# A change to a kernel

A Trainium2 kernel in Tile for eight cores. Each change is traced through the code before it is run; then its result is given, and at the end why.

## The inputs

From the reference program:

~~~python
D_MODEL = 4096
BATCH = 1
SEQ = 256
DEPTH = 1
CHUNK = 64
PLE_DIM = 256
N_Q_HEADS = 32
N_KV_HEADS = 4
GROUP = N_Q_HEADS // N_KV_HEADS
HEAD_DIM = 64
D_ATTN = N_Q_HEADS * HEAD_DIM
D_KV = N_KV_HEADS * HEAD_DIM
WINDOW = 128
WINDOW_CHUNKS = WINDOW // CHUNK
D_CONV = D_MODEL // 2
CONV_WIDTH = 31
N_BRANCHES = 2
RMS_EPS = 1e-6
LN_EPS = 1e-5
D_IN = 3 * D_CONV + 2 * D_ATTN + 2 * D_KV
kernel_name = "hybrid_conformer_conv_swa_sink_block"
_drawn_inputs = setup_float32
def setup_float32(seed: int = 0) -> dict:
    key = jax.random.key(0)
    ks = jax.random.split(key, 19)
    def nrm(k, shape, scale):
        return jax.random.normal(k, shape, jnp.float32) * scale
    return {
        "x": nrm(ks[0], (BATCH, SEQ, D_MODEL), 1.0),
        "p": nrm(ks[1], (DEPTH, BATCH, SEQ, PLE_DIM), 1.0),
        "w_in": nrm(ks[2], (DEPTH, D_MODEL, D_IN), D_MODEL ** -0.5),
        "b_in": nrm(ks[3], (DEPTH, D_IN), 0.02),
        "conv_w": nrm(ks[4], (DEPTH, CONV_WIDTH, D_CONV), CONV_WIDTH ** -0.5),
        "conv_b": nrm(ks[5], (DEPTH, D_CONV), 0.02),
        "conv_ln_g": 1.0 + nrm(ks[6], (DEPTH, D_CONV), 0.02),
        "conv_ln_b": nrm(ks[7], (DEPTH, D_CONV), 0.02),
        "attn_sinks": nrm(ks[8], (DEPTH, N_Q_HEADS), 1.0),
        "w_conv_out": nrm(ks[9], (DEPTH, D_CONV, D_MODEL), D_CONV ** -0.5),
        "w_attn_out": nrm(ks[10], (DEPTH, D_ATTN, D_MODEL), D_ATTN ** -0.5),
        "w_merge": nrm(ks[11], (DEPTH, D_MODEL, N_BRANCHES * D_MODEL), D_MODEL ** -0.5),
        "b_merge": nrm(ks[12], (DEPTH, N_BRANCHES * D_MODEL), 0.02),
        "w_out": nrm(ks[13], (DEPTH, D_MODEL, D_MODEL), D_MODEL ** -0.5),
        "pre_norm_g": 1.0 + nrm(ks[14], (DEPTH, D_MODEL), 0.02),
        "post_norm_g": 1.0 + nrm(ks[15], (DEPTH, D_MODEL), 0.02),
        "w_ple": nrm(ks[16], (DEPTH, PLE_DIM, D_MODEL), PLE_DIM ** -0.5),
        "w_ple_gate": nrm(ks[17], (DEPTH, D_MODEL, D_MODEL), D_MODEL ** -0.5),
        "ple_norm_g": 1.0 + nrm(ks[18], (DEPTH, D_MODEL), 0.02),
    }
def setup_float32(seed=0):
    import zlib
    import numpy as np
    out = dict(_drawn_inputs(seed))
    spreads = {}
    factors = {'conv_ln_g': 15.259,
     'conv_ln_b': 15.903,
     'attn_sinks': 36.86,
     'b_merge': 8.0,
     'pre_norm_g': 2.871,
     'post_norm_g': 14.498,
     'ple_norm_g': 67.256,
     'b_in': 3.68,
     'conv_b': 6.01}
    for name, (base, spread) in spreads.items():
        noise = np.random.default_rng([zlib.crc32(name.encode()), seed]).standard_normal(out[name].shape)
        drawn = base * np.exp(spread * noise) if base else spread * noise
        out[name] = __import__('jax').numpy.asarray(drawn.astype(out[name].dtype))
    for name, factor in factors.items():
        out[name] = (out[name] * factor).astype(out[name].dtype)
    return out
def setup_inputs():
    return {k: jnp.asarray(v).astype(jnp.bfloat16) for k, v in setup_float32(0).items()}
~~~

## The kernel

This version passes the check below.

~~~python
from concourse import mybir
import concourse.bass as bass
from concourse.masks import make_identity
BF = mybir.dt.bfloat16
F32 = mybir.dt.float32
ALU = mybir.AluOpType
ACTF = mybir.ActivationFunctionType
AX = mybir.AxisListType
C8 = ("core_a", "core_b", "hbm")
def input_shard_spec():
    return {
        "conv_w": (None, None, C8),
        "conv_b": (None, C8),
        "conv_ln_g": (None, C8),
        "conv_ln_b": (None, C8),
        "attn_sinks": (None, C8),
        "w_conv_out": (None, None, C8),
        "w_attn_out": (None, None, C8),
        "w_out": (None, None, C8),
        "post_norm_g": (None, C8),
        "w_ple": (None, None, C8),
        "w_ple_gate": (None, None, C8),
        "ple_norm_g": (None, C8),
    }
def kernel(tc, ins, outs):
    with tc.manual_schedule():
        build(tc, ins, outs)
def build(tc, ins, outs):
    nc = tc.nc
    out = outs[0]
    x_in, w_in = ins["x"][0], ins["w_in"][0]
    b_in, w_merge, b_merge = ins["b_in"][0], ins["w_merge"][0], ins["b_merge"][0]
    V, S, P, T = nc.vector, nc.scalar, nc.gpsimd, nc.tensor
    with tc.sbuf_pool(name="cst", bufs=1) as cst, tc.sbuf_pool(name="wp", bufs=8) as wp, \
            tc.sbuf_pool(name="tp", bufs=4) as tp, tc.psum_pool(name="pa", bufs=5) as pa, \
            tc.psum_pool(name="pm", bufs=3) as pm:
        def const(shape, dt, name, tag=""):
            return cst.tile(shape, dt, name=name, tag=tag or name)
        def tmp(shape=(128, 512), dt=F32, name="t", tag="tmp"):
            return tp.tile(list(shape), dt, name=name, tag=tag)
        def acc():
            return pa.tile([128, 512], F32, name="acc", tag="acc")
        def misc(shape=(128, 512), dt=F32):
            return pm.tile(list(shape), dt, name="misc", tag="misc")
        sem_of = {}
        def collective(shared):
            return tc.collective(replica_groups=[list(range(8))], shared_outs=[t[:] for t in shared],
                                 sems=len(shared))
        def bcast_on(cc, dst, src, pat="R p f -> S p R f", sem=None):
            sem = sem_of[id(dst)] if sem is None else sem
            inc = cc.remote_dma_broadcast_einops(dst[:], src[:], remote_sem=sem, repeat=pat)
            cc.wait_inc(sem, inc, acquire=[dst[:]])
        def run(n, body, hooks):
            for i in range(n):
                for f in hooks.get(i, ()):
                    f()
                body(i)
        ld = nc.sync.dma_start
        weight_loads = []
        def ldw(out, in_):
            d = ld(out=out, in_=in_)
            weight_loads.append(d.ins)
            if len(weight_loads) > 4:
                tc.add_manual_dep(d.ins, weight_loads[-5].name,
                                  mybir.DependencyInfo(mybir.DependencyClass.Sync, mybir.DependencyReason.DATA),
                                  reason="bound the queued weight traffic")
        xtag = ["tm00", "tm01", "tm10", "tm11"]
        xt, wA = [None] * 4, [None] * 8
        def load_x(c, eng=nc.sync):
            xt[c] = const([128, 2, 512], BF, f"xt{c}", xtag[c])
            eng.dma_start(out=xt[c][:], in_=x_in[:, 512 * c:512 * c + 512].rearrange("(h p) n -> p h n", p=128))
        def load_wA(c):
            wA[c] = wp.tile([128, 4, 3, 256], BF, name="wA", tag="w")
            for g in range(3):
                ldw(out=wA[c][:, :, g, :],
                   in_=w_in[512 * c:512 * c + 512, bass.ds(pid * 256 + 2048 * g, 256)].rearrange(
                       "(k p) n -> p k n", p=128))
        pg_row = const([18, 128], BF, "pg_row")
        load_x(0, nc.scalar)
        S.dma_start(out=pg_row[0:16, :], in_=ins["pre_norm_g"][0][0:2048].rearrange("(k c) -> k c", c=128))
        pid = nc.partition_id()
        xw = const([128, 2, 256], BF, "xw")
        ld(out=xw[:], in_=x_in[:, bass.ds(pid * 256 + 2048, 256)].rearrange("(h p) n -> p h n", p=128))
        ld(out=pg_row[16:18, :], in_=ins["pre_norm_g"][0][bass.ds(pid * 256 + 2048, 256)].rearrange(
            "(k c) -> k c", c=128))
        load_wA(0)
        sums_y, sums_e = ([const([128, 9, 1], F32, f"sums_{n}{h}") for h in range(2)] for n in "ye")
        for t in (*sums_y, *sums_e):
            V.memset(t[:, 8, :], 4096e-6)
        g_st = const([128, 8, 4], F32, "g_st")
        g_conv = const([128, 8, 2, 256], BF, "g_conv", "r8a")
        g_attn = const([128, 8, 2, 256], BF, "g_attn", "r8b")
        g_m = [const([128, 8, 4, 128], BF, f"g_m{h}", f"gm{h}") for h in range(2)]
        xlo = const([128, 16, 256], BF, "xlo", "x0")
        xhi = const([128, 8, 2, 256], BF, "xhi", "x1")
        g_sx = const([128, 8, 2], F32, "g_sx")
        g_kv = const([128, 8, 128], BF, "g_kv")
        def xg(kt):
            return xlo[:, kt, :] if kt < 16 else xhi[:, (kt - 16) // 2, kt % 2, :]
        g_ys = [sums_y[h][:, 0:8, :] for h in range(2)]
        gx = [const([128, 2, 8, 2, 128], BF, f"g_x1{h}") for h in range(2)]
        g_x1 = [[gx[h][:, q] for q in range(2)] for h in range(2)]
        shared = [xhi, g_sx, g_kv, g_st, g_conv, g_attn, *g_m, *g_ys, *g_x1[0], *g_x1[1]]
        with collective(shared) as cc:
            sem_of.update({id(t): s for t, s in zip(shared, cc.sems)})
            def bcast(dst, src, pat="R p f -> S p R f", cc=cc):
                bcast_on(cc, dst, src, pat)
            ident = const([128, 128], BF, "ident")
            make_identity(nc, ident[:])
            ones = const([128, 128], BF, "ones")
            V.memset(ones[:], 1.0)
            ones1 = const([128, 1], F32, "ones1")
            V.memset(ones1[:], 1.0)
            mhalf = const([128, 4], F32, "mhalf")
            V.memset(mhalf[:], -0.5)
            u = const([128, 2, 288], F32, "u", "s0")
            V.memset(u[:, :, 0:30], 0.0)
            mask = const([128, 128], F32, "mask")
            V.memset(mask[:], 0.0)
            V.memset(mask[0:64, 64:128], -1e30)
            pg_ps = misc([128, 18], BF)
            T.transpose(pg_ps[:], pg_row[:], ident[0:18, 0:18])
            pg = const([128, 18], F32, "pg")
            V.tensor_copy(pg[:], pg_ps[:])
            pxw = misc([128, 2, 256], BF)
            for k in range(2):
                for h in range(2):
                    T.transpose(pxw[:, k, 128 * h:128 * h + 128], xw[:, h, 128 * k:128 * k + 128], ident[:])
            vr = const([80, 128], BF, "vr")
            for g in range(4):
                P.dma_start(out=vr[2 * g:2 * g + 2, :],
                            in_=b_in[bass.ds(pid * 256 + 2048 * g, 256)].rearrange("(j c) -> j c", c=128))
            kvo = (pid >> 1) * 64
            for g in range(2):
                P.dma_start(out=vr[8:9, 64 * g:64 * g + 64], in_=b_in[bass.ds(kvo + 8192 + 256 * g, 64)].unsqueeze(0))
            P.dma_start(out=vr[9:11, :], in_=b_in[bass.ds(pid * 256 + 8704, 256)].rearrange("(j c) -> j c", c=128))
            P.dma_start(out=vr[11:73, :], in_=ins["conv_w"][0].rearrange("t (j c) -> (t j) c", c=128))
            for i, nm in enumerate(("conv_b", "conv_ln_g", "conv_ln_b")):
                P.dma_start(out=vr[73 + 2 * i:75 + 2 * i, :], in_=ins[nm][0].rearrange("(j c) -> j c", c=128))
            sink = const([128, 4], BF, "sink")
            P.dma_start(out=sink[:], in_=ins["attn_sinks"][0].partition_broadcast(128))
            ssq = const([128, 2, 4], F32, "ssq")
            accA = [acc() for _ in range(3)]
            def transposes_x(c):
                px = misc([128, 4, 256], BF)
                for k in range(4):
                    for h in range(2):
                        T.transpose(px[:, k, 128 * h:128 * h + 128], xt[c][:, h, 128 * k:128 * k + 128], ident[:])
                for k in range(4):
                    kt = 4 * c + k
                    V.tensor_scalar(xlo[:, kt, :], px[:, k, :], pg[:, kt:kt + 1], None, ALU.mult)
                for h in range(2):
                    junk = tmp((128, 512), BF, "junk", "junk")
                    S.activation(junk[:], xt[c][:, h, :], ACTF.Square, accum_out=ssq[:, h, c:c + 1])
            vc = const([128, 80], F32, "vc")
            vch = const([128, 80], F32, "vch")
            def vectors():
                vr_ps = misc([128, 80], BF)
                T.transpose(vr_ps[:, 0:79], vr[0:79, :], ident[0:79, 0:79])
                V.tensor_copy(vc[:, 0:79], vr_ps[:, 0:79])
                V.tensor_scalar(vch[:, 0:73], vc[:, 0:73], 0.5, None, ALU.mult)
            def mmA(c, k, g):
                kt = 4 * c + k
                for j in range(2):
                    T.matmul(accA[g][:, 256 * j:256 * j + 256], wA[c][:, k, g, 128 * j:128 * j + 128],
                             xg(kt), start=(kt == 0 and j == 0), stop=(kt == 31),
                             skip_group_check=True)
            xgK = wp.tile([128, 32, 128], BF, name="xgK", tag="w")
            own = (pid & 1) * 128
            def own_tokens(half):
                src = xlo[:] if half == 0 else xhi[:].rearrange("p r k t -> p (r k) t")
                V.tensor_copy(xgK[:, 16 * half:16 * half + 16, :], src[:, :, bass.ds(own, 128)])
            xws = const([128, 2, 256], BF, "xws")
            sxw = const([128, 2], F32, "sxw")
            def send_xw():
                for k in range(2):
                    V.tensor_scalar(xws[:, k, :], pxw[:, k, :], pg[:, 16 + k:17 + k], None, ALU.mult)
                bcast(xhi, xws, "R p k t -> S p R k t")
                for h in range(2):
                    junk = tmp((128, 256), BF, "junk", "junk")
                    S.activation(junk[:], xw[:, h, :], ACTF.Square, accum_out=sxw[:, h:h + 1])
                bcast(g_sx, sxw)
            def rsq(dst, src, scale, eps, n):
                t = tmp((128, n), F32, "rs", "sm")
                V.tensor_scalar(t[:], src, scale, eps, ALU.mult, ALU.add)
                P.tensor_tensor(dst, t[:], mhalf[:, 0:n], ALU.pow)
            def rsq4096(dst, parts):
                t = tmp((128, 1), F32, "rs", "sm")
                V.tensor_reduce(t[:], parts, AX.X, ALU.add)
                P.tensor_tensor(dst, t[:], mhalf[:, 0:1], ALU.pow)
            def rows(cols, n):
                hi = tmp((128, n), BF, "hi", "smb")
                V.tensor_copy(hi[:], cols)
                lo = tmp((128, n), F32, "lo", "sm")
                V.tensor_tensor(lo[:], cols, hi[:], ALU.subtract)
                ps = misc()
                for i in range(n):
                    d = tmp((128, 2, 128), BF, "dg", "dg")
                    V.tensor_scalar(d[:, 0, :], ident[:], cols[:, i:i + 1], None, ALU.mult)
                    V.tensor_scalar(d[:, 1, :], ident[:], lo[:, i:i + 1], None, ALU.mult)
                    T.matmul(ps[:, 128 * i:128 * i + 128], ones[:], d[:, 0, :], start=True, stop=False)
                    T.matmul(ps[:, 128 * i:128 * i + 128], ones[:], d[:, 1, :], start=False, stop=True)
                return ps
            rst = const([128, 2], F32, "rst")
            rbc = const([128, 256], F32, "rbc")
            rbc2 = rbc[:].unsqueeze(1).to_broadcast([128, 2, 256])
            def v2(ap):
                return ap.rearrange("p (j t) -> p j t", j=2)
            hg = const([128, 512], F32, "hg", "s1")
            def rstd():
                ss2 = const([128, 2], F32, "ss2")
                V.tensor_reduce(ss2[:], ssq[:], AX.X, ALU.add)
                ss3 = const([128, 2], F32, "ss3")
                V.tensor_reduce(ss3[:], g_sx[:].rearrange("p r h -> p h r"), AX.X, ALU.add)
                V.tensor_tensor(ss2[:], ss2[:], ss3[:], ALU.add)
                rsq(rst[:], ss2[:], 1.0 / 4096, 1e-6, 2)
            def rstd_rows():
                rps = rows(rst[:], 2)
                S.copy(rbc[:], rps[:, 0:256])
            transposes_x(0)
            load_x(1)
            for c in range(8):
                if c < 7:
                    load_wA(c + 1)
                if c < 2:
                    load_x(c + 2)
                if c < 2:
                    order = [(k, g) for g in range(3) for k in range(4)]
                else:
                    order = [(k, g) for k in range(4) for g in range(3)]
                for i, (k, g) in enumerate(order):
                    if i == 4 and c < 3:
                        transposes_x(c + 1)
                        if c == 0:
                            send_xw()
                    if i == 0 and c == 7:
                        vectors()
                    if i == 8 and c == 7:
                        rstd_rows()
                    mmA(c, k, g)
                if c == 4:
                    own_tokens(0)
                    own_tokens(1)
                    rstd()
            def glu():
                za, zb, zg = tmp(), tmp(), tmp()
                V.tensor_tensor(v2(zb[:]), v2(accA[1][:]), rbc2, ALU.mult)
                V.tensor_tensor(v2(za[:]), v2(accA[0][:]), rbc2, ALU.mult)
                V.tensor_tensor(v2(zg[:]), v2(accA[2][:]), rbc2, ALU.mult)
                tb = tmp()
                for j in range(2):
                    sl = slice(256 * j, 256 * j + 256)
                    S.activation(tb[:, sl], zb[:, sl], ACTF.Tanh, scale=0.5, bias=vch[:, 2 + j:3 + j])
                    V.tensor_scalar(za[:, sl], za[:, sl], vc[:, j:j + 1], None, ALU.add)
                    V.scalar_tensor_tensor(u[:, j, 30:286], tb[:, sl], 1.0, za[:, sl], ALU.add, ALU.mult)
                for j in range(2):
                    sl = slice(256 * j, 256 * j + 256)
                    S.activation(hg[:, sl], zg[:, sl], ACTF.Tanh, scale=0.5, bias=vch[:, 4 + j:5 + j])
                    S.activation(zg[:, sl], zg[:, sl], ACTF.Identity, bias=vc[:, 4 + j:5 + j])
                conv_taps(0, 2)
                V.scalar_tensor_tensor(hg[:], hg[:], 1.0, zg[:], ALU.add, ALU.mult)
                conv_taps(2, 6)
            sel = const([64, 128], BF, "sel")
            V.tensor_copy(sel[:, 0:64], ident[0:64, 0:64])
            V.tensor_copy(sel[:, 64:128], ident[0:64, 0:64])
            qT = const([128, 2, 256], BF, "qT")
            kvT = const([128, 256], BF, "kvT")
            kT = const([128, 256], BF, "kT")
            vb = const([128, 3, 64], BF, "vb")
            pT = [const([128, 2, 2, 128], BF, f"pT{e}") for e in range(2)]
            pbs = [None, None]
            def attn_evac():
                zk = tmp()
                V.tensor_tensor(zk[:, 0:128], accK[:, 0:128], rbc[:, bass.ds(own, 128)], ALU.mult)
                kvh = const([128, 128], BF, "kvh")
                S.activation(kvh[:], zk[:, 0:128], ACTF.Identity, bias=vc[:, 8:9])
                bcast(g_kv, kvh)
                zq = tmp()
                V.tensor_tensor(v2(zq[:]), v2(accQ[:]), rbc2, ALU.mult)
                for j in range(2):
                    S.activation(qT[:, j, :], zq[:, 256 * j:256 * j + 256], ACTF.Identity, bias=vc[:, 6 + j:7 + j])
            def attn_kv():
                V.tensor_copy(kvT[:].rearrange("p (r t) -> p r t", r=2), g_kv[:, bass.ds(pid & 6, 2), :])
                k2p = misc([128, 256])
                T.matmul(k2p[:], sel[:], kvT[0:64, :], start=True, stop=True)
                S.copy(kT[:], k2p[:])
                vp = misc([128, 3, 128], BF)
                for i in range(3):
                    T.transpose(vp[:, i, :], kvT[:, 64 * i:64 * i + 128], ident[:])
                V.tensor_copy(vb[:], vp[:, :, 64:128])
            sc = {}
            def attn_scores():
                sps = []
                for e in range(2):
                    sp = misc([128, 2, 2, 128])
                    pe = slice(64 * e, 64 * e + 64)
                    for pr in range(2):
                        T.matmul(sp[:, 0, pr, :], qT[pe, pr, 0:128], kT[pe, 0:128], start=True, stop=True)
                        for hc in range(2):
                            T.matmul(sp[64 * hc:64 * hc + 64, 1, pr, :], qT[pe, pr, 128 + 64 * hc:192 + 64 * hc],
                                     kT[pe, 64 + 64 * hc:192 + 64 * hc], start=True, stop=True)
                    sps.append(sp)
                mx = const([128, 2, 2, 2], F32, "mx")
                ss = [tmp((128, 2, 128), F32, "ss", "tmp") for _ in range(2)]
                for e in range(2):
                    V.tensor_tensor(ss[e][:], sps[e][:, 0], mask[:].unsqueeze(1).to_broadcast([128, 2, 128]), ALU.add)
                    V.tensor_reduce(mx[:, e, 1, :], sps[e][:, 1], AX.X, ALU.max)
                    V.tensor_reduce(mx[:, e, 0, :], ss[e][:], AX.X, ALU.max)
                sk = const([128, 2, 2, 2], F32, "sk")
                for e in range(2):
                    V.tensor_copy(sk[:, e], sink[:].rearrange("p (r e) -> p e r", e=2)[:, e:e + 1, :].to_broadcast(
                        [128, 2, 2]))
                def flat(t):
                    return t[:].rearrange("p e q r -> p (e q r)")
                m, nm, sd, se, den = (const([128, 2, 2, 2], F32, f"sm_{n}") for n in ("m", "nm", "sd", "se", "den"))
                V.scalar_tensor_tensor(flat(m), flat(mx), 0.125, flat(sk), ALU.mult, ALU.max)
                V.tensor_scalar(flat(nm), flat(m), -1.0, None, ALU.mult)
                V.tensor_tensor(flat(sd), flat(sk), flat(m), ALU.subtract)
                S.activation(flat(se), flat(sd), ACTF.Exp)
                pes = []
                for e in range(2):
                    pe_ = tmp((128, 2, 2, 128), F32, "pe", "tmp")
                    for qt in range(2):
                        for pr in range(2):
                            S.activation(pe_[:, qt, pr, :], ss[e][:, pr, :] if qt == 0 else sps[e][:, 1, pr, :],
                                         ACTF.Exp, scale=0.125, bias=nm[:, e, qt, pr:pr + 1],
                                         accum_out=den[:, e, qt, pr:pr + 1])
                    pes.append(pe_)
                sc.update(den=den, se=se, pes=pes, flat=flat)
            def attn_probs():
                den, se, pes, flat = (sc[n] for n in ("den", "se", "pes", "flat"))
                rd = const([128, 2, 2, 2], F32, "sm_rd")
                V.tensor_tensor(flat(rd), flat(den), flat(se), ALU.add)
                V.reciprocal(flat(rd), flat(rd))
                for e in range(2):
                    pb = const([128, 2, 2, 128], BF, f"pb{e}")
                    V.tensor_tensor(pb[:].rearrange("p q r k -> p (q r) k"), pes[e][:].rearrange("p q r k -> p (q r) k"),
                                    rd[:, e].rearrange("p q r -> p (q r)").unsqueeze(2).to_broadcast([128, 4, 128]),
                                    ALU.mult)
                    pbs[e] = pb
            def attn_pT(e):
                tps = misc([128, 2, 2, 128], BF)
                for qt in range(2):
                    for pr in range(2):
                        T.transpose(tps[:, qt, pr, :], pbs[e][:, qt, pr, :], ident[:])
                S.copy(pT[e][:], tps[:])
            ga = const([128, 512], F32, "ga")
            def attn_gate():
                zz = tmp()
                V.tensor_tensor(v2(zz[:]), v2(accG[:]), rbc2, ALU.mult)
                for j in range(2):
                    sl = slice(256 * j, 256 * j + 256)
                    S.activation(ga[:, sl], zz[:, sl], ACTF.Tanh, scale=0.5, bias=vch[:, 9 + j:10 + j])
                    S.activation(zz[:, sl], zz[:, sl], ACTF.Identity, scale=0.5, bias=vch[:, 9 + j:10 + j])
                conv_taps(14, 16)
                V.scalar_tensor_tensor(ga[:], ga[:], 1.0, zz[:], ALU.add, ALU.mult)
            def attn_pv():
                op = misc([128, 2, 256])
                for e in range(2):
                    pe = slice(64 * e, 64 * e + 64)
                    for pr in range(2):
                        T.matmul(op[pe, pr, 0:128], vb[:, 0, :], pT[e][:, 0, pr, :], start=True, stop=True)
                        for hc in range(2):
                            T.matmul(op[pe, pr, 128 + 64 * hc:192 + 64 * hc], vb[:, 1 + hc, :],
                                     pT[e][:, 1, pr, 64 * hc:64 * hc + 64], start=True, stop=True)
                ato = const([128, 2, 256], BF, "ato")
                V.tensor_tensor(ato[:].rearrange("p j t -> p (j t)"), op[:].rearrange("p j t -> p (j t)"), ga[:],
                                ALU.mult)
                bcast(g_attn, ato, "R p j t -> S p R j t")
            yc = [const([128, 256], F32, f"yc{j}") for j in range(2)]
            def conv_taps(lo, hi):
                for t in range(lo, hi):
                    for j in range(2):
                        if t == 0:
                            V.tensor_scalar(yc[j][:], u[:, j, 0:256], vch[:, 11 + j:12 + j], vc[:, 73 + j:74 + j],
                                            ALU.mult, ALU.add)
                        else:
                            V.scalar_tensor_tensor(yc[j][:], u[:, j, t:t + 256], vch[:, 11 + 2 * t + j:12 + 2 * t + j],
                                                   yc[j][:], ALU.mult, ALU.add)
            ysq = [const([128, 256], F32, f"ysq{j}") for j in range(2)]
            ysum = [const([128, 256], F32, f"ysum{s}") for s in range(2)]
            def conv_squares():
                P.tensor_tensor(ysum[0][:], yc[0][:], yc[1][:], ALU.add)
                for j in range(2):
                    S.activation(ysq[j][:], yc[j][:], ACTF.Square)
                V.tensor_tensor(ysum[1][:], ysq[0][:], ysq[1][:], ALU.add)
            ab = const([128, 4], F32, "ab")
            def conv_stats():
                stp = misc([128, 4])
                for h in range(2):
                    for s in range(2):
                        T.matmul(stp[:, 2 * s + h:2 * s + h + 1], ysum[s][:, 128 * h:128 * h + 128], ones1[:],
                                 start=True, stop=True)
                st = const([128, 4], F32, "st")
                V.tensor_copy(st[:], stp[:])
                bcast(g_st, st)
                st4 = const([128, 4], F32, "st4")
                V.tensor_reduce(st4[:], g_st[:].rearrange("p r f -> p f r"), AX.X, ALU.add)
                mu = const([128, 2], F32, "mu")
                V.tensor_scalar(mu[:], st4[:, 0:2], 1.0 / 2048, None, ALU.mult)
                mu2 = const([128, 2], F32, "mu2")
                V.tensor_tensor(mu2[:], mu[:], mu[:], ALU.mult)
                var = const([128, 2], F32, "var")
                V.scalar_tensor_tensor(var[:], st4[:, 2:4], 1.0 / 2048, mu2[:], ALU.mult, ALU.subtract)
                V.tensor_scalar(var[:], var[:], 0.0, None, ALU.max)
                rsq(ab[:, 0:2], var[:], 1.0, 1e-5, 2)
                V.scalar_tensor_tensor(ab[:, 2:4], mu[:], -1.0, ab[:, 0:2], ALU.mult, ALU.mult)
            def conv_out():
                abps = rows(ab[:], 4)
                cvo = const([128, 2, 256], BF, "cvo")
                t1, yn, th = ([const([128, 256], F32, f"cn{j}{i}") for j in range(2)] for i in range(3))
                for j in range(2):
                    V.tensor_tensor(t1[j][:], yc[j][:], abps[:, 0:256], ALU.mult)
                for j in range(2):
                    V.tensor_tensor(t1[j][:], t1[j][:], abps[:, 256:512], ALU.add)
                    S.activation(yn[j][:], t1[j][:], ACTF.Identity, scale=vc[:, 75 + j:76 + j],
                                 bias=vc[:, 77 + j:78 + j])
                    S.activation(th[j][:], yn[j][:], ACTF.Tanh, scale=0.5)
                for j in range(2):
                    V.scalar_tensor_tensor(th[j][:], th[j][:], 1.0, yn[j][:], ALU.add, ALU.mult)
                    V.scalar_tensor_tensor(cvo[:, j, :], th[j][:], 0.25, hg[:, 256 * j:256 * j + 256],
                                           ALU.mult, ALU.mult)
                bcast(g_conv, cvo, "R p j t -> S p R j t")
            accQ = acc()
            accK = acc()
            wB = [None] * 8
            def load_wB(c):
                wB[c] = wp.tile([128, 4, 384], BF, name="wB", tag="w")
                rs = slice(512 * c, 512 * c + 512)
                ldw(out=wB[c][:, :, 0:256],
                    in_=w_in[rs, bass.ds(pid * 256 + 6144, 256)].rearrange("(k p) n -> p k n", p=128))
                for g in range(2):
                    ld(out=wB[c][:, :, 256 + 64 * g:320 + 64 * g],
                       in_=w_in[rs, bass.ds(kvo + 8192 + 256 * g, 64)].rearrange("(k p) n -> p k n", p=128))
            def b1(kt):
                if kt % 4 == 0:
                    load_wB(kt // 4)
                w, k = wB[kt // 4], kt % 4
                for j in range(2):
                    T.matmul(accQ[:, 256 * j:256 * j + 256], w[:, k, 128 * j:128 * j + 128], xg(kt),
                             start=(kt == 0 and j == 0), stop=(kt == 31), skip_group_check=True)
                T.matmul(accK[:, 0:128], w[:, k, 256:384], xgK[:, kt, :], start=(kt == 0), stop=(kt == 31))
            run(32, b1, {0: [glu]})
            attn_evac()
            conv_taps(6, 13)
            accG = acc()
            wG = [None] * 4
            def b2(kt):
                c, k = kt // 8, kt % 8
                if k == 0:
                    wG[c] = wp.tile([128, 8, 256], BF, name="wG", tag="w")
                    for q in range(2):
                        ldw(out=wG[c][:, 4 * q:4 * q + 4, :],
                            in_=w_in[1024 * c + 512 * q:1024 * c + 512 * q + 512,
                                     bass.ds(pid * 256 + 8704, 256)].rearrange("(k p) n -> p k n", p=128))
                for j in range(2):
                    T.matmul(accG[:, 256 * j:256 * j + 256], wG[c][:, k, 128 * j:128 * j + 128], xg(kt),
                             start=(kt == 0 and j == 0), stop=(kt == 31), skip_group_check=True)
            run(32, b2, {30: [attn_kv]})
            conv_taps(13, 14)
            attn_gate()
            def softmax():
                attn_scores()
                conv_taps(16, 20)
                attn_probs()
                conv_taps(20, 27)
            bm = [const([128, 512], BF, f"bm{g}") for g in range(2)]
            accM = [[acc() for _ in range(2)] for _ in range(2)]
            wM = [None] * 8
            def stage_c(kt):
                c, k = kt // 4, kt % 4
                if k == 0:
                    wM[c] = wp.tile([128, 4, 2, 512], BF, name="wM", tag="w")
                    for q in range(2):
                        for g in range(2):
                            ldw(wM[c][:, 2 * q:2 * q + 2, g, :],
                                w_merge[512 * c + 256 * q:512 * c + 256 * q + 256,
                                        bass.ds(pid * 512 + 4096 * g, 512)].rearrange("(k p) n -> p k n", p=128))
                if kt in (20, 24):
                    g = (kt - 20) // 4
                    ld(out=bm[g][:], in_=b_merge[bass.ds(pid * 512 + 4096 * g, 512)].partition_broadcast(128))
                for h in range(2):
                    for g in range(2):
                        T.matmul(accM[h][g][:], xg(kt)[:, 128 * h:128 * h + 128], wM[c][:, k, g, :],
                                 start=(kt == 0), stop=(kt == 31))
            run(32, stage_c, {2: [softmax], 11: [lambda: attn_pT(0), lambda: attn_pT(1)],
                              14: [attn_pv, lambda: conv_taps(27, 31), conv_squares],
                              20: [conv_stats], 26: [conv_out]})
            tm = [[const([128, 512], F32, f"tm{h}{g}") for g in range(2)] for h in range(2)]
            for h in range(2):
                for g in (1, 0):
                    pre = tmp()
                    V.scalar_tensor_tensor(pre[:], accM[h][g][:], rst[:, h:h + 1], bm[g][:], ALU.mult, ALU.add)
                    S.activation(tm[h][g][:], pre[:], ACTF.Tanh, scale=0.5)
            def load8(src, n, tile):
                tiles = []
                for c in range(n):
                    wt = tile(c)
                    for q in range(4):
                        ldw(wt[:, 2 * q:2 * q + 2, :],
                            src[1024 * c + 256 * q:1024 * c + 256 * q + 256, :].rearrange("(k p) n -> p k n", p=128))
                    tiles.append(wt)
                return tiles
            def ring(c):
                return wp.tile([128, 8, 512], BF, name="wD", tag="w")
            wao = load8(ins["w_attn_out"][0], 2, ring)
            wco = load8(ins["w_conv_out"][0], 2, ring)
            pog = const([128, 512], BF, "pog")
            ld(out=pog[:], in_=ins["post_norm_g"][0].partition_broadcast(128))
            xo = const([128, 2, 512], BF, "xo")
            ld(out=xo[:], in_=x_in[:, bass.ds(pid * 512, 512)].rearrange("(h p) n -> p h n", p=128))
            plg = const([128, 512], BF, "plg")
            ld(out=plg[:], in_=ins["ple_norm_g"][0].partition_broadcast(128))
            pt = const([128, 2, 256], BF, "pt")
            ld(out=pt[:], in_=ins["p"][0, 0].rearrange("(h p) n -> p h n", p=128))
            wpl = const([128, 2, 512], BF, "wpl")
            ld(out=wpl[:], in_=ins["w_ple"][0].rearrange("(k p) n -> p k n", p=128))
            wo = load8(ins["w_out"][0], 4, ring)
            wgx = [const([128, 8, 512], BF, f"wgx{c}", f"x{c}") for c in range(2)]
            wg = load8(ins["w_ple_gate"][0], 4, lambda c: ring(c) if c < 2 else wgx[c - 2])
            mbs = [None, None]
            def m_transposes(h):
                mp = misc([128, 4, 128], BF)
                for j in range(4):
                    T.transpose(mp[:, j, :], mbs[h][:, 128 * j:128 * j + 128], ident[:])
                ms = const([128, 4, 128], BF, f"ms{h}")
                S.activation(ms[:], mp[:], ACTF.Copy, scale=0.5)
                bcast(g_m[h], ms, "R p j t -> S p R j t")
            for h in range(2):
                aA = acc()
                hs = slice(128 * h, 128 * h + 128)
                def d1(kt):
                    T.matmul(aA[:], g_attn[:, kt // 2, kt % 2, hs], wao[kt // 8][:, kt % 8, :],
                             start=(kt == 0), stop=(kt == 15))
                run(16, d1, {8: [lambda: m_transposes(0)]} if h == 1 else {})
                t2 = tmp()
                V.scalar_tensor_tensor(t2[:], tm[h][1][:], 1.0, aA[:], ALU.add, ALU.mult)
                aC = acc()
                for kt in range(16):
                    T.matmul(aC[:], g_conv[:, kt // 2, kt % 2, hs], wco[kt // 8][:, kt % 8, :],
                             start=(kt == 0), stop=(kt == 15))
                t1 = tmp()
                V.scalar_tensor_tensor(t1[:], tm[h][0][:], 1.0, aC[:], ALU.add, ALU.mult)
                mbs[h] = tmp((128, 512), BF, "mb", "junk")
                V.tensor_tensor(mbs[h][:], t1[:], t2[:], ALU.add)
            x1 = [None, None]
            aY = [None, None]
            def stage_e(h, hooks):
                aY[h] = acc()
                def e1(kt):
                    T.matmul(aY[h][:], g_m[h][:, kt // 4, kt % 4, :], wo[kt // 8][:, kt % 8, :],
                             start=(kt == 0), stop=(kt == 31))
                run(32, e1, hooks)
            stage_e(0, {8: [lambda: m_transposes(1)]})
            xbs = [None, None]
            for g in (pog, plg):
                P.tensor_scalar(g[:], g[:], 64.0, None, ALU.mult)
            yrs = [None, None]
            ygs = [None, None]
            def x1_norm(h):
                ys = const([128, 1], F32, f"ys{h}")
                junk = tmp((128, 512), BF, "junk", "junk")
                S.activation(junk[:], aY[h][:], ACTF.Square, accum_out=ys[:])
                bcast_on(cc, g_ys[h], ys)
                yg = tmp()
                V.tensor_tensor(yg[:], aY[h][:], pog[:], ALU.mult)
                yr = const([128, 1], F32, f"yr{h}")
                rsq4096(yr[:], sums_y[h][:].rearrange("p r o -> p (r o)"))
                xb = tmp((128, 512), BF, "xb", "junk")
                for q in range(2):
                    sl = slice(256 * q, 256 * q + 256)
                    V.scalar_tensor_tensor(xb[:, sl], yg[:, sl], yr[:], xo[:, h, sl], ALU.mult, ALU.add)
                xbs[h], yrs[h], ygs[h] = xb, yr, yg
            def x1_send(h):
                for q in range(2):
                    xps = misc([128, 2, 128], BF)
                    for j in range(2):
                        T.transpose(xps[:, j, :], xbs[h][:, 256 * q + 128 * j:256 * q + 128 * j + 128], ident[:])
                    xs = const([128, 2, 128], BF, f"xs{h}{q}")
                    S.copy(xs[:], xps[:])
                    bcast_on(cc, g_x1[h][q], xs, "R p j t -> S p R j t")
                x1[h] = const([128, 512], F32, f"x1f{h}", f"s{h}")
                V.scalar_tensor_tensor(x1[h][:], ygs[h][:], yrs[h][:], xo[:, h, :], ALU.mult, ALU.add)
            pTT = const([128, 2, 256], BF, "pTT")
            def ple_transposes():
                ppt = misc([128, 2, 256], BF)
                for k in range(2):
                    for h in range(2):
                        T.transpose(ppt[:, k, 128 * h:128 * h + 128], pt[:, h, 128 * k:128 * k + 128], ident[:])
                S.copy(pTT[:], ppt[:])
            x1_norm(0)
            stage_e(1, {17: [lambda: x1_send(0)], 24: [ple_transposes]})
            x1_norm(1)
            ple = [None, None]
            def ple_half(h):
                pps = misc()
                for k in range(2):
                    T.matmul(pps[:], pTT[:, k, 128 * h:128 * h + 128], wpl[:, k, :], start=(k == 0), stop=(k == 1))
                ple[h] = const([128, 512], F32, f"pl{h}")
                S.activation(ple[h][:], pps[:], ACTF.Copy, scale=0.5)
            korder = [(r, q, j) for q in range(2) for r in range(8) for j in range(2)]
            aF = [None, None]
            def stage_f(h, hooks):
                aF[h] = acc()
                def f1(i):
                    r, q, j = korder[i]
                    kt = 4 * r + 2 * q + j
                    T.matmul(aF[h][:], g_x1[h][q][:, r, j, :], wg[kt // 8][:, kt % 8, :],
                             start=(i == 0), stop=(i == 31))
                run(32, f1, hooks)
            ple_half(0)
            ple_half(1)
            stage_f(0, {17: [lambda: x1_send(1)]})
        g_es = [sums_e[h][:, 0:8, :] for h in range(2)]
        g_ob = [const([128, 8, 512], BF, f"g_ob{h}", f"gm{h}") for h in range(2)]
        shared = [*g_es, *g_ob]
        with collective(shared) as cc:
            sem_of.update({id(t): s for t, s in zip(shared, cc.sems)})
            def finish(h):
                th = tmp()
                S.activation(th[:], aF[h][:], ACTF.Tanh, scale=0.5)
                e = tmp()
                V.scalar_tensor_tensor(e[:], th[:], 1.0, ple[h][:], ALU.add, ALU.mult)
                es = const([128, 1], F32, f"es{h}")
                junk = tmp((128, 512), BF, "junk", "junk")
                S.activation(junk[:], e[:], ACTF.Square, accum_out=es[:])
                bcast_on(cc, g_es[h], es)
                eg = tmp()
                V.tensor_tensor(eg[:], e[:], plg[:], ALU.mult)
                er = const([128, 1], F32, f"er{h}")
                rsq4096(er[:], sums_e[h][:].rearrange("p r o -> p (r o)"))
                ob = const([128, 512], BF, f"ob{h}")
                V.scalar_tensor_tensor(ob[:], eg[:], er[:], x1[h][:], ALU.mult, ALU.add)
                bcast_on(cc, g_ob[h], ob)
                ld(out=out[0, 128 * h:128 * h + 128, :].rearrange("p (r f) -> p r f", r=8), in_=g_ob[h][:])
            finish(0)
            stage_f(1, {})
            finish(1)
~~~

## The check

Each version is built for the chip and then run in the instruction-level simulator with its race detector on. The run must end, and the outputs must be finite and agree with the reference within bounds. A version can fail by a data race, a semaphore race, a deadlock, NaN or inf, wrong values, a read of memory that it has not written, or a refusal by the build. The simulator fills memory that was never written with NaN and refuses most reads of bytes that still belong to an earlier tile. Tile gives a tile its slot at its first write; tiles of one tag take their slots in the order in which the code first writes them, while other ready work may be reordered; a deadlock over slots is found when the kernel is built.

## Change 1, to the kernel above

~~~diff
--- before.py
+++ after.py
@@ -1,6 +1,7 @@
 from concourse import mybir
 import concourse.bass as bass
 from concourse.masks import make_identity
+from concourse.replica_groups import get_cc_xor_peer_info
 BF = mybir.dt.bfloat16
 F32 = mybir.dt.float32
 ALU = mybir.AluOpType
@@ -600,39 +601,71 @@
                 S.activation(ple[h][:], pps[:], ACTF.Copy, scale=0.5)
             korder = [(r, q, j) for q in range(2) for r in range(8) for j in range(2)]
             aF = [None, None]
-            def stage_f(h, hooks):
-                aF[h] = acc()
+            def stage_f(h, cols, hooks):
+                t = acc()
+                n = cols.stop - cols.start
                 def f1(i):
                     r, q, j = korder[i]
                     kt = 4 * r + 2 * q + j
-                    T.matmul(aF[h][:], g_x1[h][q][:, r, j, :], wg[kt // 8][:, kt % 8, :],
+                    T.matmul(t[:, 0:n], g_x1[h][q][:, r, j, :], wg[kt // 8][:, kt % 8, cols],
                              start=(i == 0), stop=(i == 31))
                 run(32, f1, hooks)
+                return t
             ple_half(0)
             ple_half(1)
-            stage_f(0, {17: [lambda: x1_send(1)]})
+            aF[0] = stage_f(0, slice(0, 512), {17: [lambda: x1_send(1)]})
         g_es = [sums_e[h][:, 0:8, :] for h in range(2)]
-        g_ob = [const([128, 8, 512], BF, f"g_ob{h}", f"gm{h}") for h in range(2)]
-        shared = [*g_es, *g_ob]
+        g_ob = [const([128, 2, 8, 256], BF, f"g_ob{h}", f"gm{h}") for h in range(2)]
+        pieces = [[g_ob[h][:, q] for q in range(2)] for h in range(2)]
+        shared = [*g_es, *pieces[0], *pieces[1]]
         with collective(shared) as cc:
             sem_of.update({id(t): s for t, s in zip(shared, cc.sems)})
-            def finish(h):
-                th = tmp()
-                S.activation(th[:], aF[h][:], ACTF.Tanh, scale=0.5)
-                e = tmp()
-                V.scalar_tensor_tensor(e[:], th[:], 1.0, ple[h][:], ALU.add, ALU.mult)
-                es = const([128, 1], F32, f"es{h}")
+            eg = [const([128, 512], F32, f"eg{h}", f"tm0{h}") for h in range(2)]
+            es = [const([128, 2], F32, f"es{h}") for h in range(2)]
+            def gate_piece(h, t, cols, i):
+                n = cols.stop - cols.start
+                th, e = tmp(), tmp()
+                S.activation(th[:, 0:n], t[:, 0:n], ACTF.Tanh, scale=0.5)
+                V.scalar_tensor_tensor(e[:, 0:n], th[:, 0:n], 1.0, ple[h][:, cols], ALU.add, ALU.mult)
                 junk = tmp((128, 512), BF, "junk", "junk")
-                S.activation(junk[:], e[:], ACTF.Square, accum_out=es[:])
-                bcast_on(cc, g_es[h], es)
-                eg = tmp()
-                V.tensor_tensor(eg[:], e[:], plg[:], ALU.mult)
+                S.activation(junk[:, 0:n], e[:, 0:n], ACTF.Square, accum_out=es[h][:, i:i + 1])
+                return e
+            def send_out(h):
                 er = const([128, 1], F32, f"er{h}")
                 rsq4096(er[:], sums_e[h][:].rearrange("p r o -> p (r o)"))
-                ob = const([128, 512], BF, f"ob{h}")
-                V.scalar_tensor_tensor(ob[:], eg[:], er[:], x1[h][:], ALU.mult, ALU.add)
-                bcast_on(cc, g_ob[h], ob)
-                ld(out=out[0, 128 * h:128 * h + 128, :].rearrange("p (r f) -> p r f", r=8), in_=g_ob[h][:])
-            finish(0)
-            stage_f(1, {})
-            finish(1)
+                ob = [const([128, 256], BF, f"ob{h}{q}", f"cn{h}{q}") for q in range(2)]
+                for q in range(2):
+                    sl = slice(256 * q, 256 * q + 256)
+                    V.scalar_tensor_tensor(ob[q][:], eg[h][:, sl], er[:], x1[h][:, sl], ALU.mult, ALU.add)
+                for arm in tc.SwitchCoreId([mybir.EngineType.Pool], n=256):
+                    rank = arm.logical % 8
+                    to = get_cc_xor_peer_info(arm.logical, rank, node_id_4=arm.node_id_4)
+                    for q in range(2):
+                        cc.remote_dma(pieces[h][q][:, rank, :], ob[q][:], remote_sem=sem_of[id(pieces[h][q])],
+                                      pid=to.peer_pid, routing_id=to.peer_routing_id,
+                                      dma_engine_mask=to.peer_dma_mask)
+                    if rank == 0:
+                        chip = [arm.logical + r for r in range(8)]
+                        inc = sum(get_cc_xor_peer_info(c, r, node_id_4=arm.node_id_4).peer_dma_mask.bit_count()
+                                  for r, c in enumerate(chip))
+                        for q in range(2):
+                            cc.wait_inc(sem_of[id(pieces[h][q])], inc, acquire=[pieces[h][q]])
+                with tc.If(pid == 0):
+                    for q in range(2):
+                        ld(out=out[0, 128 * h:128 * h + 128, :].rearrange("p (r f) -> p r f", r=8)[
+                            :, :, 256 * q:256 * q + 256], in_=pieces[h][q])
+            full, left, right = slice(0, 512), slice(0, 384), slice(384, 512)
+            e = gate_piece(0, aF[0], full, 0)
+            bcast_on(cc, g_es[0], es[0][:, 0:1])
+            V.tensor_tensor(eg[0][:], e[:], plg[:], ALU.mult)
+            send_out(0)
+            aL = stage_f(1, left, {})
+            e = gate_piece(1, aL, left, 0)
+            V.tensor_tensor(eg[1][:, left], e[:, 0:384], plg[:, left], ALU.mult)
+            aR = stage_f(1, right, {})
+            e = gate_piece(1, aR, right, 1)
+            est = const([128, 1], F32, "est")
+            V.tensor_tensor(est[:], es[1][:, 0:1], es[1][:, 1:2], ALU.add)
+            bcast_on(cc, g_es[1], est)
+            V.tensor_tensor(eg[1][:, right], e[:, 0:128], plg[:, right], ALU.mult)
+            send_out(1)
~~~

### Trace

1. The hunks, in order.
- Import: `get_cc_xor_peer_info` is new.
- `stage_f(h, cols, hooks)`: takes a column slice, allocates `t = acc()` (pool `pa`, 5 banks), writes `t[:, 0:n]`, reads `wg[...][:, kt % 8, cols]`, returns `t`.
- `aF[0] = stage_f(0, slice(0, 512), ...)` keeps the hook at 17.
- `g_ob` becomes `[128, 2, 8, 256]` on tags `gm0`, `gm1`; four `pieces` replace two shared tiles, so six semaphores instead of four.
- `eg` on tags `tm00`, `tm01`; `es` `[128, 2]`; `ob` as two 256-column tiles on tags `cn{h}{q}`; `est` is new.
- `finish` splits into `gate_piece` and `send_out`; the output broadcast becomes a per-core `remote_dma` inside `tc.SwitchCoreId`, with a wait for rank 0 only and a store under `tc.If(pid == 0)`.
- Tail: half 0 whole, half 1 as 384 + 128 columns.

2. `stage_f` indices. Trip i=0: `korder[0]` = (0,0,0), kt=0, `wg[0][:, 0, cols]`, start. Trip 16: (0,1,0), kt=2. Trip 31: (7,1,1), kt=31, `wg[3][:, 7, cols]`, stop. For `left` n=384 and for `right` n=128; the output shapes [128,384] and [128,128] match the moving operand. Each group owns one tile of one bank, so the `start` flag clears no other open group. The Trainium skill says the zero region is the whole 2 KiB bank; `aL` and `aR` are separate banks, so the second start does not touch the first sum.

3. Bank rotation. Do five `acc` slots suffice? The late sequence is aY0, aY1, aF0, aL, aR. aY0 and aY1 were last read in `x1_norm` by the Square and the `pog` multiply. `aR` needs at most a slot freed by earlier work already issued, not by anything after it. T writes `aR` while S reads `aL`: different banks, no collision. Closed.

4. Are the weights still present? `wg[0..1]` are in the ring, `wgx` on `x0`, `x1`. No later tile takes tag `w`, `x0` or `x1`, so two further passes find them intact. `g_x1[1]` is sent at trip 17 of the half-0 pass and acquired by `bcast_on` in the first collective. Closed.

5. `tmp` and `junk` rotation (4 slots each). The `tmp` sequence from E: yg0, yg1, th, e (half 0), th, e (left), th, e (right). The left pair takes the slots of yg0 and yg1, last read in `x1_send(0)` and `x1_send(1)`, both earlier in the code. The right pair takes the half-0 slots; `e` there was last read by `V.tensor_tensor(eg[0][:], e[:], plg[:], ALU.mult)`, also earlier. `e` (left) is read into `eg[1][:, left]` before the right pass begins. No cycle.

6. Reused tags. `tm00` held `xt0`, then `tm[0][0]`, then `eg[0]`: each 2048 bytes; `tm[0][0]` is last read in the D stage at `t1`. `tm01` likewise with `tm[0][1]`. `cn{j}{i}` in `conv_out` are named by j and i: cn00 and cn10 are `t1`, cn01 and cn11 are `yn`, 1024 bytes each; `ob` needs 512, and those readers are in `conv_out`. Space falls by the old ob0 and ob1 tiles. Closed.

7. Statistics. `es[0]` column 0 is written by the accumulator output, and only `es[0][:, 0:1]` is sent; column 1 of `es[0]` is neither written nor read. `es[1]` columns 0 and 1 are both written before `est` adds them. `g_es[1]` has one broadcast, and slot 8 of `sums_e` holds the memset 4096e-6. The sum over 384 + 128 columns equals the old sum over 512. `eg[1]` is filled as [0,384) and [384,512) before `send_out(1)` reads both 256-column halves. Every byte has a writer.

8. Operands: `ple[1][:, 384:512]`, `e[:, 0:128]` and `plg[:, right]` all have width 128. `V.scalar_tensor_tensor` for `ob` has SBUF inputs `eg`, `er` and `x1` on 128 partitions from partition 0. S and V touch PSUM only as a Tanh input. No DMA touches PSUM and no Pool operand is in PSUM. Legal.

9. Remote traffic. On rank 3, `get_cc_xor_peer_info(arm.logical, 3, ...)` addresses logical xor 3, which is rank 0 of an eight-aligned chip; rank 0 uses xor 0, itself. The destination `pieces[h][q][:, rank, :]` is [128,256] and the source `ob[q]` is [128,256]. Ranks fill disjoint slots 0..7, so rank 0's piece is complete after eight sends.

10. Semaphore count. Could a wait be met by the wrong increments? Each piece has its own semaphore, with one send per core into it. `inc` sums `peer_dma_mask.bit_count()` over the eight (c, r) pairs, the same arguments that the senders use for `dma_engine_mask`. The wait therefore needs the whole total, not a part. That a send raises the remote semaphore by one per mask bit is not printed; the Trainium skill says each participating engine posts one strongly ordered +1 after its data, which agrees. No semaphore is reused for half 1.

11. Does a sender overtake rank 0's readers of `g_m`? `g_m[h]` shares tag `gm{h}` and is last read by stage E's matmuls. The pieces are listed in `shared_outs` of the second collective, the same handover the former `g_ob` used, and sends also follow an `er` that needs rank 0's `es` for that half, issued after its stage E. Closed for rank 0.

12. Cycle check. Rank 0's Pool stops in `wait_inc` for half 0 until all eight cores send half 0. Those sends need `g_es[0]` from all cores, which rank 0 issued before its wait. No core needs rank 0's `est` for half 0. For half 1, ranks 1..7 wait for rank 0's `est`, which follows its half-0 wait on Pool; that wait ends without them reaching half 1. No cycle. T's `stage_f(1, ...)` needs nothing from Pool after the first collective.

13. Store. The block under `tc.If(pid == 0)` reads `pieces[h][q]` [128,8,256] into columns 512r + 256q, which matches core r owning columns 512r..512r+511. The read follows the acquire recorded by Pool's switch; without an ordering here slots 1..7 would be raced, but the acquire names exactly the AP read. Both q together cover 4096 columns, and both h cover 256 rows.

14. The other cores write nothing to `out`. Is that an unwritten output? The earlier code stored the full result on every core; whether the check takes the result from core 0 or from every core is not printed. Within the printed lines, no core reads an unwritten piece: ranks 1..7 skip the store. This remains the open point, with the helper's exact signature and the legality of a self-send.

15. Weighing: tags, banks, semaphore totals, column arithmetic and the cross-core order all close. The riskiest new access is Sync's read of `pieces[h][q]` on core 0, closed by `cc.wait_inc(sem_of[id(pieces[h][q])], inc, acquire=[pieces[h][q]])`. The residual doubt is the output left unwritten on seven cores, which would show as NaN if all were compared. The forecast is a pass.

Verdict before the run: it passes the check (chance of passing: 69 in 100).

### Result

The version passed the check.

## Why change 1 passed

A near version read memory that it had not written, or went out of bounds:

~~~text
concourse.bass_interp.WorkerFailure: Worker process crashed during simulation: 2 (exit code 1), 3 (exit code 1), 4 (exit code 1), 5 (exit code 1), 6 (exit code 1), 7 (exit code 1), 8 (exit code 1)
Worker 2 raised RuntimeError: Attempt to read data for sbuf tensor g_ob0_1557 (id: 203) accessed memory that's potentially conflicting with
- g_m0_140 (line 39, id: 17)
(The other workers' errors are in this exception's `raised`, and on stderr.)
~~~

From that version to this one:

~~~diff
--- before.py
+++ after.py
@@ -651,7 +651,8 @@
                         for q in range(2):
                             cc.wait_inc(sem_of[id(pieces[h][q])], inc, acquire=[pieces[h][q]])
-                for q in range(2):
-                    ld(out=out[0, 128 * h:128 * h + 128, :].rearrange("p (r f) -> p r f", r=8)[
-                        :, :, 256 * q:256 * q + 256], in_=pieces[h][q])
+                with tc.If(pid == 0):
+                    for q in range(2):
+                        ld(out=out[0, 128 * h:128 * h + 128, :].rearrange("p (r f) -> p r f", r=8)[
+                            :, :, 256 * q:256 * q + 256], in_=pieces[h][q])
             full, left, right = slice(0, 512), slice(0, 384), slice(384, 512)
             e = gate_piece(0, aF[0], full, 0)
~~~

Only rank 0 receives the output pieces. Each arm sends with a peer that depends on its own rank, `get_cc_xor_peer_info(arm.logical, rank, ...)`, and only the `rank == 0` arm announces a count. On the other seven cores nothing in this collective writes `g_ob`, whose slot on tags `gm0`, `gm1` last held `g_m`. The line that keeps the change right is `with tc.If(pid == 0):` around the store.

The near version lacks it: every core ran `ld(... in_=pieces[h][q])`. Workers 2 to 8, seven of eight, crashed; the one error printed, worker 2's, is a read of `g_ob0_1557` where `g_m0_140` still lay. Worker 1, likely rank 0, is not listed. The announced count did not hold those cores: `wait_inc` by default executes nothing, and the join pads the other arms up to rank 0's total, so a read after it proceeds there. The rule that decides, that bytes still belonging to an earlier tile may not be read, is stated in the check and shown by the message.

On rank 0 the same read is safe: eight sends fill slots 0 to 7, and `acquire=[pieces[h][q]]` makes the store wait for the summed increments. The pass also shows that the check accepts a store on core 0 alone. Chip behaviour: not run.

The trace in hindsight. The forecast was right, and step 14 decided it: "ranks 1..7 skip the store". Step 15 then named another line, the `wait_inc`, which both versions have; the run shows that the guard is what separates these two versions.

Step 12 is false in "Rank 0's Pool stops in `wait_inc`" and in `est` following "its half-0 wait on Pool": the call only announces a count and holds no engine; the absence of a cycle stands. Step 13 is incomplete in "slots 1..7 would be raced": rank 0 also sends its own piece by `remote_dma`, so slot 0 depends on the count as well.

Steps 9 and 10 rested on the unprinted helper and on a guess about increments per mask bit. The pass settles, for the simulator, the count, the self-send and the output left unwritten on seven cores.

To carry over. When a broadcast to all cores becomes a send to one core, check that every later read of the destination is confined to that core; a count announced in one arm does not make the bytes written on the others.
